# A change to a kernel

A Trainium2 kernel in Tile. Each change is traced through the code before it is run; then its result is given, and at the end why.

## The inputs

From the reference program:

~~~python
D_MODEL = 1024
BATCH = 1
SEQ = 256
DEPTH = 2
GRID_W = 64
CTX_LEN = 256
N_MIXERS = 3
N_POOL_LAYERS = len(range(0, DEPTH, N_MIXERS))
N_DIFF_LAYERS = len(range(1, DEPTH, N_MIXERS))
N_NAT_LAYERS = len(range(2, DEPTH, N_MIXERS))
D_FF = ((8 * D_MODEL // 3 + 255) // 256) * 256
N_MOD = 9
POOL_WINDOWS = (2, 4, 8, 16)
POOL_GROUPS = len(POOL_WINDOWS)
POOL_GW = D_MODEL // POOL_GROUPS
DIFF_HEADS = 8
DIFF_HD = D_MODEL // DIFF_HEADS // 2
NAT_HEADS = 16
NAT_HD = D_MODEL // NAT_HEADS
NAT_WIN_ROWS = 8
NAT_WIN_COLS = 16
ROPE_THETA = 10000.0
Q_BLOCK = 128
NORM_EPS = 1e-6
HEAD_DIM = 64
N_A_LAYERS = DEPTH // 2
N_B_LAYERS = DEPTH - N_A_LAYERS
MEM_LEN = 256
MEM_HEADS = 4
MEM_W = MEM_HEADS * HEAD_DIM
RWKV_HEADS = (D_MODEL - MEM_W) // HEAD_DIM
RWKV_W = RWKV_HEADS * HEAD_DIM
DECAY_LORA = 64
AAA_LORA = 64
GATE_LORA = 128
RWKV_SHIFT_W = 3 * RWKV_W + DECAY_LORA + AAA_LORA + GATE_LORA
A_IN_W = RWKV_SHIFT_W + MEM_W
DIL_GROUP_HEADS = 4
BLOCK = 128
def setup_inputs(seed=0):
    out = dict(first_inputs(seed))
    for name, value in second_inputs(seed + 1).items():
        if name != "x":
            out[name + "_2"] = value
    return out
def setup_inputs(seed=0):
    import zlib
    import numpy as np
    out = dict(_drawn_inputs(seed))
    spreads = {}
    factors = {'ffn_pre_norm_2': 4.526,
     'mix_norm_2': 3.098,
     'ffn_post_norm_2': 5.571,
     'mem_norm_2': 8.0,
     'mem_q_norm_2': 8.0,
     'mem_k_norm_2': 8.0,
     'a_w_up_2': 4.593,
     'a_a0_2': 3.288,
     'a_kk_scale_2': 51.008,
     'a_k_a_2': 5.88,
     'a_lnx_g_2': 26.386,
     'a_lnx_b_2': 53.551,
     'b_q_norm_2': 8.0,
     'kv_norm_2': 8.0,
     'kv_k_norm_2': 8.0,
     'rel_bias_2': 12.093}
    for name, (base, spread) in spreads.items():
        noise = np.random.default_rng([zlib.crc32(name.encode()), seed]).standard_normal(out[name].shape)
        drawn = base * np.exp(spread * noise) if base else spread * noise
        out[name] = __import__('jax').numpy.asarray(drawn.astype(out[name].dtype))
    for name, factor in factors.items():
        out[name] = (out[name] * factor).astype(out[name].dtype)
    return out
~~~

## The kernel

This version passes the check below. Parts that the changes do not touch are left out, as marked.

~~~python
import math
from contextlib import ExitStack
import concourse.bass as bass
import concourse.tile as tile
from concourse import mybir
from concourse._compat import with_exitstack
F32 = mybir.dt.float32
F32R = mybir.dt.float32r
I32 = mybir.dt.int32
AF = mybir.ActivationFunctionType
ALU = mybir.AluOpType
AX = mybir.AxisListType
PSUM = bass.MemoryType.PSUM
DRAM = bass.MemoryType.DRAM
D = 1024
NC = 8
T = 256
# ... lines 18 to 24 left out
NCONST = sum(w for _, w in CONSTS)
MAGIC = 0x5F3759DF
# ... lines 27 to 48 stand in the diff
        nc.sync.dma_start(out=t, in_=self.a["consts"])
# ... lines 50 to 52 left out
            o += w
# ... lines 54 to 60 stand in the diff
        return self.msp.tile([128, 512], F32, tag="ms", name=name)
    def sm(self, shape, name="sm", tag=None):
        return self.smp.tile(shape, F32, tag=tag or name, name=name)
    def wblk(self, src, n):
        nc = self.nc
        raw = self.rawp.tile([128, 2048], F32, tag="raw", name="raw")
        nc.sync.dma_start(out=raw[:, :n], in_=src)
        hi = self.whp.tile([128, 2048], F32R, tag="hi", name="whi")
        lo = self.wlp.tile([128, 2048], F32R, tag="lo", name="wlo")
        h = n // 2
        for s in (slice(0, h), slice(h, n)):
            nc.scalar.copy(out=hi[:, s], in_=raw[:, s])
            nc.vector.tensor_sub(lo[:, s], raw[:, s], hi[:, s].bitcast(F32))
# ... lines 74 to 79 left out
    def split(self, hi, lo, x):
        self.nc.scalar.copy(out=hi, in_=x)
        self.nc.vector.tensor_sub(lo, x, hi.bitcast(F32))
    def scaled_split(self, hi, lo, x, col):
        self.nc.scalar.mul(out=hi, in_=x, mul=col)
        self.nc.vector.scalar_tensor_tensor(out=lo, in0=x, scalar=col, in1=hi.bitcast(F32), op0=ALU.mult, op1=ALU.subtract)
    def rsqrt(self, out, v, n):
# ... lines 87 to 92 left out
        for i in range(3):
            o = out if i == 2 else y
# ... lines 95 to 110 stand in the diff
            nc.tensor.matmul(ps[:, t:t + 1], lhsT=acc[:, t * 128:(t + 1) * 128], rhs=self.ones[:, 0:1], start=True, stop=True)
        v = self.sm([128, 2], "st_v")
        nc.vector.tensor_scalar(out=v, in0=ps[:, 0:2], scalar1=1.0 / D, scalar2=EPS, op0=ALU.mult, op1=ALU.add)
        r = self.sm([128, 2], "st_r")
        self.rsqrt(r, v, 2)
        if not bc:
            return r, None
        dg = self.page(name="dg", n=256)
        for t in range(2):
            nc.vector.tensor_scalar(out=dg[:, t * 128:(t + 1) * 128], in0=self.ident, scalar1=r[:, t:t + 1], scalar2=None, op0=ALU.mult)
        pb = self.ms("rbp")
        nc.tensor.matmul(pb[:, 0:T], lhsT=self.ones, rhs=dg, start=True, stop=True)
# ... lines 123 to 134 stand in the diff
    def swiglu_in(self, w, j, k0, xh, xl, gh, gl, sl):
        nc = self.nc
        n = sl.stop - sl.start
        wh, wl = w
        pg, pu = self.mm("pg_"), self.mm("pu_")
        for g, ps in ((0, pg), (1, pu)):
            for k in range(NC):
                c = slice(k * 256 + g * 128, k * 256 + g * 128 + 128)
                self.mac3(ps[:, :n], wh[:, c], wl[:, c], xh[k][:, sl], xl[k][:, sl], k == 0, k == NC - 1)
        sg = self.page(name="sg")
        nc.scalar.activation(out=sg[:, :n], in_=pg[:, :n], func=AF.Silu)
        nc.vector.tensor_tensor(out=sg[:, :n], in0=sg[:, :n], in1=pu[:, :n], op=ALU.mult)
        nc.scalar.copy(out=gh[:, sl], in_=sg[:, :n])
        nc.vector.tensor_sub(gl[:, sl], sg[:, :n], gh[:, sl].bitcast(F32))
    def ffn_first(self, s, x, w_in, w_out, gm, streams, post, lead=3, tail=3, fill=()):
        nc = self.nc
        norm, xh, xl = x
        full = slice(0, T * len(streams))
        parts = [slice(c, c + T) for c in streams]
        for half in range(2):
            g = {}
            def w1(j):
                g[j] = self.page(F32R, "gh"), self.page(F32R, "gl")
                return self.wblk(w_in[half * HALF + j], 2048)
            j0 = 0
            if half == 0 and len(parts) > 1:
                ws = []
                for i, sl in enumerate(parts):
                    norm(i)
                    for j in range(lead):
                        if i == 0:
                            ws.append(w1(j))
                        self.swiglu_in(ws[j], j, 0, xh, xl, *g[j], sl)
                j0 = lead
# ... lines 169 to 177 stand in the diff
            def p2(d, w, sl):
                n = sl.stop - sl.start
                ps = self.mm("py")
                for k in range(HALF):
                    c = slice(k * 128, k * 128 + 128)
                    self.mac3(ps[:, :n], w[0][:, c], w[1][:, c], g[k][0][:, sl], g[k][1][:, sl], k == 0, k == HALF - 1)
# ... lines 184 to 192 stand in the diff
                for i, sl in enumerate(parts):
                    for d in range(cut, NC):
                        p2(d, ws[d - cut], sl)
                    post(i)
            elif half == 1:
                post(0)
    def ada_setup(self):
# ... lines 200 to 202 left out
        self.sc = self.cst.tile([128, NC, 32], F32, name="sc")
        nc.vector.memset(self.sc, 0.0)
        nc.scalar.activation(out=self.sc[:, :, 0:2], in_=cc, func=AF.Silu)
        self.mod = [self.cst.tile([128, 72, 2], F32, name=f"mod{l}") for l in range(2)]
    def ada_steps(self, l, r):
# ... lines 208 to 210 left out
        def step(k):
            if k == 0:
                box["ps"] = self.mm("adp")
            raw = self.rawp.tile([128, 2048], F32, tag="raw", name="raw")
            nc.sync.dma_start(out=raw[:, :ng * 512], in_=a["ada_w"][l, k * 128:(k + 1) * 128, r * 2048:r * 2048 + ng * 512])
            for j in range(ng):
                nc.tensor.matmul(box["ps"][32 * j:32 * j + 32, :], lhsT=self.sc[:, k, :], rhs=raw[:, j * 512:(j + 1) * 512],
                                 start=k == 0, stop=k == NC - 1, tile_position=(0, 32 * j))
            if k == NC - 1:
# ... lines 220 to 226 stand in the diff
                nc.vector.tensor_tensor(
                    out=self.mod[l][:, r * 16:r * 16 + ng * 4, :].rearrange("p (j q) s -> p j q s", q=4),
                    in0=pt[:, 0:4 * m].rearrange("p (q j t) -> p j q t", q=4, t=32)[:, :, :, 0:2],
                    in1=b.rearrange("p (j q o) -> p j q o", q=4, o=1).to_broadcast([128, ng, 4, 2]), op=ALU.add)
        return [lambda k=k: step(k) for k in range(NC)]
    def vec(self, name, i=0, n=1):
        o = VEC[name] + i
        return self.vecs[:, o:o + n]
# ... lines 235 to 237 left out
    def scale_cols(self, l, n, m, name):
        t = self.cst.tile([128, NC, 2], F32, name=name)
        g = self.vec("norm_g", (l * 3 + n) * 8, 8).rearrange("p (k o) -> p k o", o=1)
        self.nc.vector.scalar_tensor_tensor(out=t, in0=self.mod[l][:, m * 8:m * 8 + 8, :], scalar=1.0,
                                            in1=g.to_broadcast([128, NC, 2]), op0=ALU.add, op1=ALU.mult)
        return lambda k, i: t[:, k, i:i + 1]
    def gate_cols(self, l, m, name):
        t = self.cst.tile([128, NC, 2], F32, name=name)
        self.nc.vector.tensor_scalar(out=t, in0=self.mod[l][:, m * 8:m * 8 + 8, :], scalar1=0.5, scalar2=None, op0=ALU.mult)
# ... lines 247 to 253 stand in the diff
            p = self.page(name="pp", n=272)
# ... lines 255 to 261 stand in the diff
                o = self.page(name="pw", n=272)
                lo, hi = 8 - w // 2, 264 + w // 2 - 2 * half
                if 2 * half == w:
                    nc.vector.tensor_add(o[:, 8:264], cur[:, 8 - half:264 - half], cur[:, 8:264])
                else:
                    nc.vector.tensor_add(o[:, lo:hi], cur[:, lo:hi], cur[:, lo + half:hi + half])
                cur, half = o, 2 * half
# ... lines 269 to 273 left out
            self.split(*par[k], dd)
        for d in range(NC):
            g, e = d // 2, d % 2
            ps = self.mm("pps")
# ... lines 278 to 284 stand in the diff
        lam = self.sm([64, 2], "lam")
        dl = self.vec("diff_lam", 0, 4)
        for i in range(2):
            nc.vector.tensor_tensor(out=lam[:, i:i + 1], in0=dl[0:64, 2 * i:2 * i + 1], in1=dl[0:64, 2 * i + 1:2 * i + 2], op=ALU.mult)
        pl = self.ms("lamp")
# ... lines 290 to 292 left out
        nlam = self.cst.tile([128, 1], F32, name="nlam")
        nc.vector.tensor_sub(nlam, le[:, 1:2], le[:, 0:1])
        nc.vector.tensor_scalar(out=nlam, in0=nlam, scalar1=-LI, scalar2=None, op0=ALU.add)
        subg = self.cst.tile([128, 1], F32, name="subg")
        nc.vector.tensor_scalar(out=subg, in0=self.vec("diff_subln_g"), scalar1=1.0 - LI, scalar2=None, op0=ALU.mult)
# ... lines 298 to 304 stand in the diff
            nc.vector.tensor_tensor(out=x, in0=x, in1=self.cos, op=ALU.mult)
            nc.vector.tensor_add(out, x, t)
        def fm(ps, w, e, sl):
            for k in range(NC):
                c = slice(k * 256 + e * 128, k * 256 + e * 128 + 128)
                self.mac3(ps, w[0][:, c], w[1][:, c], xh[k][:, sl], xl[k][:, sl], k == 0, k == NC - 1)
        def tm(ps, w, t):
            for k in range(NC):
                c = slice(k * 256, k * 256 + 256)
                sl = slice(t * 128, t * 128 + 128)
                self.mac3(ps, xh[k][:, sl], xl[k][:, sl], w[0][:, c], w[1][:, c], k == 0, k == NC - 1)
        oh = [self.page(F32R, "oh") for _ in range(NC)]
        for b in range(4):
# ... lines 318 to 338 left out
            for e in range(2):
                ps = self.mm("pk")
                fm(ps[:, :T], wk, e, slice(T, 2 * T))
# ... lines 342 to 346 left out
            po = self.ms("po")
            l = self.sm([128, 4, 2], "al")
            for e in range(2):
                for t in range(2):
                    n = e * 2 + t
# ... lines 352 to 358 stand in the diff
                        nm = self.sm([128, 1], "anm")
# ... lines 360 to 363 left out
                    c = self.sm([128, 1], "ac")
# ... lines 365 to 371 stand in the diff
                    nc.scalar.copy(out=at, in_=pt)
# ... lines 373 to 384 left out
            nc.vector.tensor_scalar(out=f, in0=f, scalar1=1.0 / 128, scalar2=EPS, op0=ALU.mult, op1=ALU.add)
            self.rsqrt(f, f, 4)
            nc.vector.tensor_tensor(out=f, in0=f, in1=r0, op=ALU.mult)
# ... lines 388 to 394 stand in the diff
                o = oh[2 * b + e]
                self.scaled_split(o[:, 0:T], o[:, T:2 * T], pt[:, e * 256:e * 256 + 256], subg)
        for b in range(4):
            w = self.wblk(wo[b], 2048)
            for e in range(2):
                d = 2 * b + e
                ps = self.mm("pwo")
# ... lines 402 to 408 stand in the diff
            for f in steps:
                f()
        w_in = lambda l, n: a["ffn_w_in"][l * 2 + n]
        w_out = lambda l, n: a["ffn_w_out"][l * 2 + n]
# ... lines 413 to 429 stand in the diff
            self.ffn_first(s, (mod_norm(l, 0, 0, x, f"A{l}0"), *x), w_in(l, 0), w_out(l, 0), (l, 2), (0, T), post, fill=fill)
            run(fill)
            if l == 0:
# ... lines 433 to 436 left out
                A = self.scale_cols(0, 1, 4, "A01")
                co = self.cst.tile([128, NC, 2], F32, name="pco")
                nc.vector.tensor_tensor(out=co, in0=self.mod[0][:, 40:48, :],
                                        in1=self.vec("pool_scale", 0, 8).rearrange("p (k o) -> p k o", o=1).to_broadcast([128, NC, 2]), op=ALU.mult)
                def mix(i):
                    self.pool_stream(s, i, st[i][1], A, self.mcol(0, 3), lambda k, i: co[:, k, i:i + 1])
# ... lines 443 to 448 left out
                self.ffn_first(s, (norm, *x), w_in(0, 1), w_out(0, 1), (0, 8), (0, T), post, fill=nxt)
                run(nxt)
            else:
# ... lines 452 to 455 left out
                post(0)
# ... lines 457 to 469 stand in the diff
        for k in range(n):
            c = slice(k * wc + e * 128, k * wc + e * 128 + 128)
            self.mac3(ps, w[0][:, c], w[1][:, c], *x[k], k == 0, k == n - 1)
    def tm(self, ps, w, t, x):
        for k in range(NC):
            c = slice(k * 256, k * 256 + 256)
            xt = [q[:, t * 128:t * 128 + 128] for q in x[k]]
            self.mac3(ps, *xt, w[0][:, c], w[1][:, c], k == 0, k == NC - 1)
# ... lines 478 to 484 stand in the diff
            pg, pu = self.mm("pg_"), self.mm("pu_")
            self.fm(pg[:, :T], w, 0, x)
            self.fm(pu[:, :T], w, 1, x)
            m = self.page(name="sg")
            nc.vector.tensor_tensor(out=m[:, 0:T], in0=pg[:, :T], in1=rb, op=ALU.mult)
            nc.scalar.activation(out=m[:, 0:T], in_=m[:, 0:T], func=AF.Silu)
            nc.vector.tensor_tensor(out=m[:, T:2 * T], in0=pu[:, :T], in1=rb, op=ALU.mult)
            nc.vector.tensor_tensor(out=m[:, 0:T], in0=m[:, 0:T], in1=m[:, T:2 * T], op=ALU.mult)
            p = self.page(F32R, "g2")
            g.append((p[:, 0:T], p[:, T:2 * T]))
            self.split(*g[j], m[:, 0:T])
        for d in range(NC):
            ps = self.mm("py")
            for half in range(2):
                w = self.wblk(w_out[half * NC + d], HALF * 128)
# ... lines 500 to 506 stand in the diff
        for b in range(2 * nb):
# ... lines 508 to 518 left out
            nc.scalar.square(out=sq, in_=o)
            ss = self.sm([128, 8], "kss")
            nc.vector.reduce_sum(ss, sq.rearrange("p (h d) -> p h d", d=64), axis=AX.X)
            nc.vector.tensor_scalar(out=ss, in0=ss, scalar1=1.0 / 64, scalar2=EPS, op0=ALU.mult, op1=ALU.add)
# ... lines 523 to 529 stand in the diff
            kt = self.page(name="kvt")
            nc.scalar.copy(out=kt, in_=pt)
            ks.append(kt)
        return ks, vs
    def query(self, ps, gain, ss, i):
        nc = self.nc
        q = self.page(name="qz", n=256)
        nc.scalar.mul(out=q, in_=ps, mul=gain)
        sq = self.page(name="qs", n=256)
        nc.scalar.square(out=sq, in_=ps)
# ... lines 540 to 542 left out
    def query_scale(self, ss, r, n, name):
# ... lines 544 to 549 left out
        nc.vector.tensor_scalar(out=v, in0=v, scalar1=EPS, scalar2=None, op0=ALU.add)
# ... lines 551 to 555 left out
    def attend_out(self, po, l, out):
        nc = self.nc
        rl = self.sm([128, 8], "rl")
        nc.vector.reciprocal(rl, l)
# ... lines 560 to 566 stand in the diff
        for e in range(2):
            self.split(*out[e], pt[:, e * T:e * T + T])
    def mem_attention(self, q, sc, kv, out):
        nc = self.nc
        kt, v = kv[0][0], kv[1][0]
        po = self.ms("mpo")
# ... lines 573 to 579 stand in the diff
            nc.vector.reduce_max(mx, ps.rearrange("p (t k) -> p t k", t=2), axis=AX.X)
            nc.vector.scalar_tensor_tensor(out=mx, in0=mx, scalar=-1.0, in1=sc[:, :, h], op0=ALU.mult, op1=ALU.mult)
# ... lines 582 to 588 stand in the diff
            et = self.page(name="met")
            nc.scalar.copy(out=et, in_=pt)
# ... lines 591 to 595 left out
    def project_out(self, s, w, y, n):
        nc = self.nc
        for b in range(4):
            wb = self.wblk(w[b], n * 256)
            for e in range(2):
# ... lines 601 to 611 stand in the diff
        for i in range(3):
# ... lines 613 to 635 left out
        for q in range(3):
# ... lines 637 to 639 left out
            raw = {}
# ... lines 641 to 646 left out
        gain = self.query_gain("mem_q_norm", "mem_k_norm", 0)
        qz = [self.query(project(20 + e, wq)[:, :T], gain, sq3, e) for e in range(2)]
        sc = self.query_scale(sq3, r, 4, "mq")
        self.mem_attention(qz, sc, kv, y[6:8])
    def rwkv_pairs(self, q, raw, wa, gl, up, y):
        nc = self.nc
        mm = nc.tensor.matmul
# ... lines 654 to 669 left out
        pt = self.ms("rnt")
        for t in range(2):
            nc.tensor.transpose(pt[0:4, t * 128:t * 128 + 128], rn[:, t * 4:t * 4 + 4], self.ident)
        rt = self.page(name="rnr", n=256)
        nc.scalar.copy(out=rt[0:4, :], in_=pt[0:4, 0:T])
        AR, MN, NV, TQ, TOK, GB = {}, {}, {}, {}, {}, {}
        pc = self.sm([128, 2, 4], "pc")
# ... lines 677 to 683 stand in the diff
            for i, nm in ((0, 0), (1, 6)):
                nc.scalar.activation(out=sg[:, i * T:i * T + T], in_=pz[i][:, 0:T], func=AF.Exp, scale=-1.0, bias=self.nwa[:, nm + c:nm + c + 1])
            nc.vector.tensor_scalar(out=sg, in0=sg, scalar1=1.0, scalar2=None, op0=ALU.add)
            nc.vector.reciprocal(sg, sg)
            aa = sg[:, T:2 * T]
            cs = self.page(name="cs", n=256)
            nc.vector.tensor_tensor_scan(cs, self.smask, sg[:, 0:T], 0.0, ALU.mult, ALU.add)
# ... lines 691 to 696 left out
            pb = self.ms("rnb")
# ... lines 698 to 705 left out
            nc.vector.tensor_scalar(out=aa, in0=aa, scalar1=-1.0, scalar2=self.vec("a_k_a", c), op0=ALU.add, op1=ALU.mult)
            nc.vector.scalar_tensor_tensor(out=k0, in0=aa, scalar=1.0, in1=k0, op0=ALU.add, op1=ALU.mult)
# ... lines 708 to 720 stand in the diff
                        for h in H:
                            mm(p4[h, x, n, :], lhsT=lt(h, n), rhs=rh(h, n), start=True, stop=True)
                return ps, p4
            A = lambda h, n: ar[h, 0, n, :]
            R = lambda h, n: ar[h, 1, n, :]
            B = lambda h, n: bk[h, 0, n, :]
            K = lambda h, n: bk[h, 1, n, :]
            I = lambda h, n: self.ident[h, h]
            V = lambda h, n: v0[h, n * 64:n * 64 + 64]
            px, _ = grid((B, A), (A, B))
# ... lines 731 to 742 left out
            pm, _ = grid((K, A), (B, R))
            MN[e] = self.page(name="mn")
            o0, i1 = m8(MN[e], self.gmask, 2)
            i0, _ = m8(pm, self.gmask, 2)
            nc.vector.tensor_tensor(out=o0, in0=i0, in1=i1, op=ALU.mult)
            pn, _ = grid((K, R), (V, I))
            NV[e] = self.page(name="nv")
            nc.vector.tensor_tensor(out=v4(NV[e][:, 0:T]), in0=v4(pn[:, 0:T]), in1=self.gmask[:, 64:128].rearrange("p (o i) -> p o i", o=1).to_broadcast([128, 4, 64]), op=ALU.mult)
            nc.scalar.copy(out=NV[e][:, T:2 * T], in_=pn[:, T:2 * T])
            pk, _ = grid((B, I), (K, I))
# ... lines 753 to 755 left out
            NV[e] = NV[e].rearrange("p (x n i) -> p x n i", x=2, n=4)
# ... lines 757 to 763 stand in the diff
                z = self.page(name="z", n=256)
                nc.scalar.copy(out=z, in_=pz[:, 0:T])
                T_, Q_ = (lambda h, n: t4[h, 0, n, :]), (lambda h, n: t4[h, 1, n, :])
                Z_ = lambda h, n: v4(z)[h, n, :]
                w = T if lv == 5 else 2 * T
                pd, _ = grid((Q_, Z_), (Z_, Q_)) if lv < 5 else grid((Q_, Z_))
                nt = self.page(name="tq")
                nc.vector.tensor_tensor(out=nt[:, 0:w], in0=pd[:, 0:w], in1=tq[:, 0:w], op=ALU.add)
# ... lines 772 to 774 left out
        st = None
        for n in range(4):
            pw = self.ms("pw")
            p3 = pw[:, 0:128].rearrange("p (e i) -> p e i", e=2)
            for e in range(2):
                for h in H:
                    if st is not None:
                        mm(p3[h, e, :], lhsT=AR[e][h, 0, n, :], rhs=st[h, e, :], start=True, stop=False)
                    mm(p3[h, e, :], lhsT=MN[e][h, 0, n, :], rhs=NV[e][h, 1, n, :], start=st is None, stop=True)
            w = self.sm([128, 2, 64], "rw")
            nc.vector.tensor_copy(w, p3)
            pu = self.ms("pu")
            u3 = pu[:, 0:128].rearrange("p (e i) -> p e i", e=2)
            for e in range(2):
                for h in H:
                    mm(u3[h, e, :], lhsT=TQ[e][h, n, :], rhs=w[h, e, :], start=True, stop=True)
# ... lines 791 to 797 stand in the diff
                        mm(n3[h, e, :], lhsT=TOK[e][h, 0, n, :], rhs=u[h, e, :], start=True, stop=False)
                        mm(n3[h, e, :], lhsT=TOK[e][h, 1, n, :], rhs=NV[e][h, 1, n, :], start=False, stop=True)
                ns = self.sm([128, 2, 64], "rs")
# ... lines 801 to 807 stand in the diff
                    if st is not None:
                        mm(y3[h, e, :], lhsT=AR[e][h, 1, n, :], rhs=st[h, e, :], start=True, stop=False)
                    mm(y3[h, e, :], lhsT=MN[e][h, 1, n, :], rhs=u[h, e, :], start=st is None, stop=False)
                    mm(y3[h, e, :], lhsT=NV[e][h, 0, n, :], rhs=NV[e][h, 1, n, :], start=False, stop=True)
            nc.scalar.copy(out=yt[:, n], in_=y3)
            st = ns
# ... lines 814 to 817 left out
        bc = lambda t: t.rearrange("p (g o) -> p g o", o=1).to_broadcast([128, 8, 64])
        nc.vector.tensor_tensor(out=y8, in0=y8, in1=bc(mean), op=ALU.subtract)
        sq = self.page(name="ysq").rearrange("p (g i) -> p g i", g=8)
        nc.scalar.square(out=sq, in_=y8)
        var = self.sm([128, 8], "yvr")
        nc.vector.reduce_sum(var, sq, axis=AX.X)
# ... lines 824 to 830 stand in the diff
                    mm(pf[h, e * T + n * 64:e * T + n * 64 + 64], lhsT=yt[h, n, e, :], rhs=self.ident[h, h], start=True, stop=True)
        for e in range(2):
            c = 2 * q + e
            o = self.page(name="yo", n=256)
            nc.scalar.activation(out=o, in_=pf[:, e * T:e * T + T], func=AF.Identity, scale=self.vec("a_lnx_g", c), bias=self.vec("a_lnx_b", c))
            nc.vector.tensor_tensor(out=o, in0=o, in1=GB[e][:, T:2 * T], op=ALU.add)
            nc.vector.tensor_tensor(out=o, in0=o, in1=GB[e][:, 0:T], op=ALU.mult)
            self.split(*y[c], o)
    def memory_kv(self, l):
        nc = self.nc
        ms = [self.page(name="mem") for _ in range(4)]
        for i in range(4):
# ... lines 843 to 849 stand in the diff
        self.nc.vector.tensor_tensor(out=g, in0=self.vec(q, l), in1=self.vec(k, l), op=ALU.mult)
# ... lines 851 to 857 stand in the diff
# ... lines 858 to 863 left out
# ... lines 864 to 870 stand in the diff
        self.skew = self.drp.tile([12, 128, L], F32, name="skew")
        nc.sync.dma_start(out=self.skew, in_=ok[0:12, 0:L].rearrange("p (o l) -> p o l", o=1).to_broadcast([12, 128, L]))
# ... lines 873 to 879 stand in the diff
# ... lines 880 to 888 left out
        sc = self.query_scale(s3, r, 16, "dq")
        po = self.ms("dpo")
        l = self.sm([128, 8], "dl")
        flat = self.skew.rearrange("h c l -> (h c l)")
        for hh in range(4):
            bt = [self.page(name="bt", n=256) for _ in range(3)]
# ... lines 895 to 899 left out
            for t in range(2):
                n = 128 * (t + 1)
                ex = [self.page(name="dx", n=256) for _ in range(3)]
# ... lines 903 to 909 stand in the diff
# ... lines 910 to 916 left out
# ... lines 917 to 923 stand in the diff
                    nc.scalar.copy(out=et[:, 0:384], in_=pt[:, 0:384])
# ... lines 925 to 927 left out
        self.mem_attention(q[6:8], sc[:, :, 12:16], mkv, y[2:4])
    def second_block(self, s):
        a = self.a
        def parts(n):
            p = [self.page(F32R, "ym") for _ in range(n)]
            return [(t[:, 0:T], t[:, T:2 * T]) for t in p]
        g = lambda n, l: lambda k: self.vec(n, l * 8 + k)
# ... lines 935 to 949 left out
VECS = [("norm_g", 48), ("ada_b", 144), ("pool_scale", 8), ("final_g", 8), ("diff_subln_g", 1), ("diff_lam", 4),
# ... lines 951 to 958 left out
def model_kernel(ctx, tc, a, out):
    nc = tc.nc
# ... lines 961 to 975 stand in the diff
# ... lines 976 to 1050 left out
        lo, hi = np.clip(t - w // 2, 0, 255), np.clip(t - w // 2 + w - 1, 0, 255)
# ... lines 1052 to 1075 left out
~~~

## The check

Each version is built for the chip and then run in the instruction-level simulator with its race detector on. The run must end, and the outputs must be finite and agree with the reference within bounds. A version can fail by a data race, a semaphore race, a deadlock, NaN or inf, wrong values, a read of memory that it has not written, or a refusal by the build. The simulator fills memory that was never written with NaN and refuses most reads of bytes that still belong to an earlier tile. Tile gives a tile its slot at its first write; tiles of one tag take their slots in the order in which the code first writes them, while other ready work may be reordered; a deadlock over slots is found when the kernel is built. The race detector takes semaphore waits and drains, with what follows from them, as order. Queue order serves between TensorE's matmuls and transposes, except in the row-tile case below; on another engine it does not order a compute instruction's write after an earlier compute instruction's read, whatever the distance. It also counts as data races, when nothing orders them, two engines on one PSUM bank and 32-partition quadrant, reads included; two matmuls from different row tiles of one tiling mode into one bank and quadrant; and two Pool instructions in which different Q7 cores both read or both write the same 16 partitions, the cores being counted from each operand's start partition. A wait on an engine's compute instruction covers its earlier compute instructions. Most reads of SBUF or PSUM bytes last written under another tensor's name are refused, padding included.

## Change 1, to the kernel above

~~~diff
--- before.py
+++ after.py
@@ -27,22 +27,27 @@
 class Core:
     def __init__(self, ctx, tc, a):
         self.tc, self.nc, self.a = tc, tc.nc, a
-        p = lambda **k: ctx.enter_context(tc.tile_pool(**k))
-        self.cst = p(name="cst", bufs=1)
-        self.res = p(name="res", bufs=1)
-        self.rawp = p(name="rawp", bufs=2)
-        self.whp = p(name="whp", bufs=4)
-        self.wlp = p(name="wlp", bufs=4)
-        self.pgp = p(name="pgp", bufs=44)
-        self.smp = p(name="smp", bufs=3)
-        self.mmp = p(name="mmp", bufs=6, space=PSUM)
-        self.msp = p(name="msp", bufs=2, space=PSUM)
+        self.ctx, self.scope = ctx, None
+        self.cst = self.pool("cst", 1)
+        self.res = self.pool("res", 1)
+        self.smp = self.pool("smp", 2)
+        self.mmp = self.pool("mmp", 3, space=PSUM)
+        self.msp = self.pool("msp", 5, space=PSUM)
+        self.drp = self.pool("drp", 1, space=DRAM)
         nc = self.nc
         self.ones = self.cst.tile([128, 128], F32, name="ones")
         nc.vector.memset(self.ones, 1.0)
-        self.drp = p(name="drp", bufs=1, space=DRAM)
         self.magic = self.cst.tile([128, 1], I32, name="magic")
         nc.vector.memset(self.magic, MAGIC)
+    def pool(self, name, bufs, ctx=None, **k):
+        return (ctx or self.ctx).enter_context(self.tc.tile_pool(name=name, bufs=bufs, **k))
+    def stage(self, name, raw, w, full, half):
+        if self.scope is not None:
+            self.scope.close()
+        self.scope = ExitStack()
+        p = lambda n, b: self.pool(n + name, b, self.scope)
+        self.rawp, self.whp, self.wlp = p("rawp", raw), p("whp", w), p("wlp", w)
+        self.pgp, self.hpp = p("pgp", full), p("hpp", half)
     def load_consts(self):
         nc = self.nc
         t = self.cst.tile([128, NCONST], F32, name="consts")
@@ -54,7 +59,9 @@
         self.vecs = self.cst.tile([128, NV], F32, name="vecs")
         nc.sync.dma_start(out=self.vecs, in_=self.a["vecs"])
     def page(self, dt=F32, name="pg", n=512):
-        return self.pgp.tile([128, n], dt, tag="pg", name=name)
+        if n > 272:
+            return self.pgp.tile([128, n], dt, tag="pg", name=name)
+        return self.hpp.tile([128, n], dt, tag="hp", name=name)
     def mm(self, name="mm"):
         return self.mmp.tile([128, 512], F32, tag="mm", name=name)
     def ms(self, name="ms"):
@@ -95,16 +102,15 @@
             nc.vector.scalar_tensor_tensor(out=u, in0=y, scalar=-0.5, in1=y, op0=ALU.mult, op1=ALU.mult)
             nc.vector.tensor_tensor(out=u, in0=u, in1=v, op=ALU.mult)
             nc.vector.scalar_tensor_tensor(out=o, in0=u, scalar=1.5, in1=y, op0=ALU.add, op1=ALU.mult)
-    def stats(self, chunks, c0, name, bc=True):
+    def stats(self, x, bc=True):
         nc = self.nc
         acc = self.page(name="acc", n=256)
         for k in range(NC):
-            x = chunks[k][:, c0:c0 + T]
             if k == 0:
-                nc.scalar.square(out=acc, in_=x)
+                nc.scalar.square(out=acc, in_=x[k])
             else:
                 q = self.page(name="sq", n=256)
-                nc.scalar.square(out=q, in_=x)
+                nc.scalar.square(out=q, in_=x[k])
                 nc.vector.tensor_add(acc, acc, q)
         ps = self.ms("ssp")
         for t in range(2):
@@ -123,12 +129,12 @@
         rb = self.page(name="rb", n=256)
         nc.scalar.copy(out=rb, in_=pb[:, 0:T])
         return r, rb
-    def modulate(self, chunks, c0, rb, A, B, xh, xl):
+    def modulate(self, s, i, rb, A, B, xh, xl):
         nc = self.nc
         for k in range(NC):
-            sl = slice(c0, c0 + T)
+            sl = slice(i * T, i * T + T)
             h = self.page(name="h", n=256)
-            nc.vector.tensor_tensor(out=h, in0=chunks[k][:, sl], in1=rb, op=ALU.mult)
+            nc.vector.tensor_tensor(out=h, in0=s[k][i], in1=rb, op=ALU.mult)
             nc.vector.tensor_scalar(out=h, in0=h, scalar1=A(k), scalar2=B(k), op0=ALU.mult, op1=ALU.add)
             nc.scalar.copy(out=xh[k][:, sl], in_=h)
             nc.vector.tensor_sub(xl[k][:, sl], h, xh[k][:, sl].bitcast(F32))
@@ -169,9 +175,8 @@
             elif half == 0:
                 norm(0)
             for j in range(j0, HALF):
-                for _ in range(3):
-                    if fill:
-                        fill.pop(0)()
+                if fill:
+                    fill.pop(0)()
                 self.swiglu_in(w1(j), j, 0, xh, xl, *g[j], full)
             if half == 0:
                 gate = self.gate_cols(*gm, f"gate{gm[0]}{gm[1]}")
@@ -184,9 +189,11 @@
                 for i, q in enumerate(parts):
                     if q.start >= sl.start and q.stop <= sl.stop:
                         o = slice(q.start - sl.start, q.stop - sl.start)
-                        nc.vector.scalar_tensor_tensor(out=s[d][:, q], in0=ps[:, o], scalar=gate(d, i), in1=s[d][:, q], op0=ALU.mult, op1=ALU.add)
+                        nc.vector.scalar_tensor_tensor(out=s[d][i], in0=ps[:, o], scalar=gate(d, i), in1=s[d][i], op0=ALU.mult, op1=ALU.add)
             cut = NC - tail if half == 1 and len(parts) > 1 else NC
             for d in range(cut):
+                if fill:
+                    fill.pop(0)()
                 p2(d, self.wblk(w_out[half * NC + d], HALF * 128), full)
             if cut < NC:
                 ws = [self.wblk(w_out[half * NC + d], HALF * 128) for d in range(cut, NC)]
@@ -220,7 +227,7 @@
                 m = 32 * ng
                 row = self.page(name="adr")
                 nc.scalar.copy(out=row[:m, :], in_=box["ps"][:m, :])
-                pt = self.mm("adt")
+                pt = self.ms("adt")
                 for q in range(4):
                     nc.tensor.transpose(pt[:, q * m:(q + 1) * m], row[:m, q * 128:(q + 1) * 128], self.ident[:m, :m])
                 b = self.vec("ada_b", l * 72 + r * 16, ng * 4)
@@ -247,7 +254,6 @@
         return lambda k, i: t[:, k, i:i + 1]
     def pool_stream(self, s, i, rb, A, B, coef):
         nc = self.nc
-        c0 = i * T
         par = {}
         for k in range(NC):
             w = 2 << (k // 2)
@@ -255,7 +261,7 @@
             nc.gpsimd.memset(p[:, 0:8], 0.0)
             nc.gpsimd.memset(p[:, 264:272], 0.0)
             h = p[:, 8:264]
-            nc.vector.tensor_tensor(out=h, in0=s[k][:, c0:c0 + T], in1=rb, op=ALU.mult)
+            nc.vector.tensor_tensor(out=h, in0=s[k][i], in1=rb, op=ALU.mult)
             nc.vector.tensor_scalar(out=h, in0=h, scalar1=A(k, i), scalar2=B(k, i), op0=ALU.mult, op1=ALU.add)
             cur, half = p, 1
             while half < w:
@@ -278,7 +284,7 @@
             for q in range(2):
                 c = slice((g * 2 + q) * 256 + e * 128, (g * 2 + q) * 256 + e * 128 + 128)
                 self.mac3(ps[:, :T], self.pw[0][:, c], self.pw[1][:, c], *par[g * 2 + q], q == 0, q == 1)
-            nc.vector.scalar_tensor_tensor(out=s[d][:, c0:c0 + T], in0=ps[:, :T], scalar=coef(d, i), in1=s[d][:, c0:c0 + T], op0=ALU.mult, op1=ALU.add)
+            nc.vector.scalar_tensor_tensor(out=s[d][i], in0=ps[:, :T], scalar=coef(d, i), in1=s[d][i], op0=ALU.mult, op1=ALU.add)
     def diff_attention(self, s, xh, xl, norm1, wqkv, wo, gate):
         nc = self.nc
         LI = LAM_INIT
@@ -298,7 +304,7 @@
         def rope(out, ps):
             x = self.page(name="rx", n=256)
             nc.scalar.copy(out=x, in_=ps)
-            pr = self.mm("prot")
+            pr = self.ms("prot")
             nc.tensor.matmul(pr[:, :T], lhsT=self.perm, rhs=x, start=True, stop=True)
             t = self.page(name="rt", n=256)
             nc.vector.tensor_tensor(out=t, in0=pr[:, :T], in1=self.sin, op=ALU.mult)
@@ -352,7 +358,7 @@
                     mx = self.sm([128, 2], "amx")
                     ex = []
                     for j in range(2):
-                        ps = self.mm("psc")
+                        ps = self.ms("psc")
                         pr = slice(64 * j, 64 * j + 64)
                         nc.tensor.matmul(ps, lhsT=q[e][pr, t * 128:t * 128 + 128], rhs=kt[e][pr, :], start=True, stop=True)
                         nc.vector.reduce_max(mx[:, j:j + 1], ps, axis=AX.X)
@@ -365,7 +371,7 @@
                     nc.vector.reciprocal(c, l[:, n, 1:2])
                     nc.vector.scalar_tensor_tensor(out=c, in0=l[:, n, 0:1], scalar=c, in1=nlam, op0=ALU.mult, op1=ALU.mult)
                     nc.vector.scalar_tensor_tensor(out=ex[0], in0=ex[1], scalar=c, in1=ex[0], op0=ALU.mult, op1=ALU.add)
-                    pt = self.mm("pat")
+                    pt = self.ms("pat")
                     for m in range(4):
                         nc.tensor.transpose(pt[:, m * 128:m * 128 + 128], ex[0][:, m * 128:m * 128 + 128], self.ident)
                     at = self.page(name="at")
@@ -388,7 +394,7 @@
             on = self.page(name="on")
             for n in range(4):
                 nc.vector.tensor_scalar(out=on[:, n * 128:n * 128 + 128], in0=po[:, n * 128:n * 128 + 128], scalar1=f[:, n:n + 1], scalar2=None, op0=ALU.mult)
-            pt = self.mm("pot")
+            pt = self.ms("pot")
             for n in range(4):
                 nc.tensor.transpose(pt[:, n * 128:n * 128 + 128], on[:, n * 128:n * 128 + 128], self.ident)
             for e in range(2):
@@ -402,7 +408,7 @@
                 for k in range(NC):
                     c = slice(k * 256 + e * 128, k * 256 + e * 128 + 128)
                     self.mac3(ps[:, :T], w[0][:, c], w[1][:, c], oh[k][:, 0:T], oh[k][:, T:2 * T], k == 0, k == NC - 1)
-                nc.vector.scalar_tensor_tensor(out=s[d][:, 0:T], in0=ps[:, :T], scalar=gate(d, 0), in1=s[d][:, 0:T], op0=ALU.mult, op1=ALU.add)
+                nc.vector.scalar_tensor_tensor(out=s[d][0], in0=ps[:, :T], scalar=gate(d, 0), in1=s[d][0], op0=ALU.mult, op1=ALU.add)
     def first_block(self, s):
         nc, a = self.nc, self.a
         def run(steps):
@@ -413,17 +419,17 @@
         st = {}
         run(self.ada_steps(0, 0))
         for i in range(2):
-            st[i] = self.stats(s, i * T, "st")
+            st[i] = self.stats([t[i] for t in s])
         rest = [f for r in range(1, 5) for f in self.ada_steps(0, r)]
         nxt = [f for r in range(5) for f in self.ada_steps(1, r)]
         def mod_norm(l, n, m, x, name):
             A = self.scale_cols(l, n, m + 1, name)
             B = self.mcol(l, m)
-            return lambda i: self.modulate(s, i * T, st[i][1], lambda k: A(k, i), lambda k: B(k, i), *x)
+            return lambda i: self.modulate(s, i, st[i][1], lambda k: A(k, i), lambda k: B(k, i), *x)
         def parts():
             return [self.page(F32R, "xh") for _ in range(NC)], [self.page(F32R, "xl") for _ in range(NC)]
         def post(i):
-            st[i] = self.stats(s, i * T, "st")
+            st[i] = self.stats([t[i] for t in s])
         for l in range(2):
             fill = rest if l == 0 else []
             x = parts()
@@ -457,13 +463,13 @@
                 x = parts()
                 self.ffn_first(s, (mod_norm(1, 2, 6, x, "A12"), *x), w_in(1, 1), w_out(1, 1), (1, 8), (0,), post)
         for k in range(NC):
-            nc.vector.tensor_tensor(out=s[k][:, 0:T], in0=s[k][:, 0:T], in1=st[0][1], op=ALU.mult)
-            nc.vector.tensor_scalar(out=s[k][:, 0:T], in0=s[k][:, 0:T], scalar1=self.vec("final_g", k), scalar2=None, op0=ALU.mult)
+            nc.vector.tensor_tensor(out=s[k][0], in0=s[k][0], in1=st[0][1], op=ALU.mult)
+            nc.vector.tensor_scalar(out=s[k][0], in0=s[k][0], scalar1=self.vec("final_g", k), scalar2=None, op0=ALU.mult)
     def gained(self, s, gain):
         out = []
         for k in range(NC):
             p = self.page(F32R, "xg")
-            self.scaled_split(p[:, 0:T], p[:, T:2 * T], s[k][:, 0:T], gain(k))
+            self.scaled_split(p[:, 0:T], p[:, T:2 * T], s[k], gain(k))
             out.append((p[:, 0:T], p[:, T:2 * T]))
         return out
     def fm(self, ps, w, e, x, n=NC, wc=256):
@@ -478,7 +484,7 @@
     def ffn_second(self, s, gain, w_in, w_out, before=None):
         nc = self.nc
         x = self.gained(s, gain)
-        rb = self.stats(s, 0, "st2")[1]
+        rb = self.stats(s)[1]
         g = []
         for j in range(2 * HALF):
             w = self.wblk(w_in[j], 2048)
@@ -500,7 +506,7 @@
                 for k in range(HALF):
                     c = slice(k * 128, k * 128 + 128)
                     self.mac3(ps[:, :T], w[0][:, c], w[1][:, c], *g[half * HALF + k], half == 0 and k == 0, half == 1 and k == HALF - 1)
-            nc.vector.scalar_tensor_tensor(out=s[d][:, 0:T], in0=ps[:, :T], scalar=0.5, in1=s[d][:, 0:T], op0=ALU.mult, op1=ALU.add)
+            nc.vector.scalar_tensor_tensor(out=s[d], in0=ps[:, :T], scalar=0.5, in1=s[d], op0=ALU.mult, op1=ALU.add)
     def head_kv(self, x, r, w, nb):
         nc = self.nc
         ks, vs = [], []
@@ -523,7 +529,7 @@
             self.rsqrt(ss, ss, 8)
             nc.vector.tensor_tensor(out=o.rearrange("p (h d) -> p h d", d=64), in0=o.rearrange("p (h d) -> p h d", d=64),
                                     in1=ss.rearrange("p (h o) -> p h o", o=1).to_broadcast([128, 8, 64]), op=ALU.mult)
-            pt = self.mm("pkt")
+            pt = self.ms("pkt")
             for e in range(2):
                 for t in range(2):
                     nc.tensor.transpose(pt[:, e * T + t * 128:e * T + t * 128 + 128], o[:, t * T + e * 128:t * T + e * 128 + 128], self.ident)
@@ -560,7 +566,7 @@
         o = self.page(name="ao")
         nc.vector.tensor_tensor(out=o.rearrange("p (h d) -> p h d", d=64), in0=po.rearrange("p (h d) -> p h d", d=64),
                                 in1=rl.rearrange("p (h o) -> p h o", o=1).to_broadcast([128, 8, 64]), op=ALU.mult)
-        pt = self.mm("aot")
+        pt = self.ms("aot")
         for e in range(2):
             for t in range(2):
                 nc.tensor.transpose(pt[:, e * T + t * 128:e * T + t * 128 + 128], o[:, t * T + e * 128:t * T + e * 128 + 128], self.ident)
@@ -573,7 +579,7 @@
         l = self.sm([128, 8], "ml")
         for h in range(4):
             pr = slice(64 * (h % 2), 64 * (h % 2) + 64)
-            ps = self.mm("mps")
+            ps = self.ms("mps")
             for t in range(2):
                 nc.tensor.matmul(ps[:, t * T:t * T + T], lhsT=q[h // 2][pr, t * 128:t * 128 + 128], rhs=kt[pr, (h // 2) * T:(h // 2) * T + T], start=True, stop=True)
             mx = self.sm([128, 2], "mmx")
@@ -582,7 +588,7 @@
             ex = self.page(name="mex")
             for t in range(2):
                 nc.scalar.activation(out=ex[:, t * T:t * T + T], in_=ps[:, t * T:t * T + T], func=AF.Exp, bias=mx[:, t:t + 1], scale=sc[:, t, h:h + 1], accum_out=l[:, t * 4 + h:t * 4 + h + 1])
-            pt = self.mm("mpt")
+            pt = self.ms("mpt")
             for m in range(2):
                 for t in range(2):
                     nc.tensor.transpose(pt[:, m * T + t * 128:m * T + t * 128 + 128], ex[:, t * T + m * 128:t * T + m * 128 + 128], self.ident)
@@ -601,11 +607,11 @@
                 ps = self.mm("pwo")
                 self.fm(ps[:, :T], wb, e, y, n)
                 d = 2 * b + e
-                nc.vector.tensor_tensor(out=s[d][:, 0:T], in0=ps[:, :T], in1=s[d][:, 0:T], op=ALU.add)
+                nc.vector.tensor_tensor(out=s[d], in0=ps[:, :T], in1=s[d], op=ALU.add)
     def rwkv_mix(self, s, y):
         nc, a = self.nc, self.a
         x = self.gained(s, lambda k: self.vec("mix_norm", k))
-        r, rb = self.stats(s, 0, "stm")
+        r, rb = self.stats(s)
         self.nwa = self.sm([128, 12], "nwa")
         nc.vector.tensor_scalar(out=self.nwa, in0=self.vec("a_w0", 0, 12), scalar1=-1.0, scalar2=None, op0=ALU.mult)
         lora = [self.page(name="lora") for _ in range(3)]
@@ -677,7 +683,7 @@
         for e in range(2):
             c = 2 * q + e
             k0, r0, v0 = raw[c]
-            pz = [self.mm("pz") for _ in range(2)]
+            pz = [self.ms("pz") for _ in range(2)]
             for i in range(2):
                 mm(pz[i][:, 0:T], lhsT=up(c)[H[i], :], rhs=wa[H[i], :], start=True, stop=True)
             sg = self.page(name="sgm")
@@ -708,13 +714,13 @@
             nc.vector.tensor_tensor(out=bk[:, 1], in0=v4(k0), in1=v4(pinv), op=ALU.mult)
             nc.vector.scalar_tensor_tensor(out=k0, in0=r0, scalar=self.vec("a_r_k", c), in1=k0, op0=ALU.mult, op1=ALU.mult)
             GB[e] = self.page(name="gb")
-            pg = self.mm("pgb")
+            pg = self.ms("pgb")
             mm(pg[:, 0:T], lhsT=up(6 + c), rhs=gl, start=True, stop=True)
             mm(pg[:, T:2 * T], lhsT=self.blk, rhs=k0, start=True, stop=True)
             nc.scalar.copy(out=GB[e][:, 0:T], in_=pg[:, 0:T])
             nc.vector.tensor_tensor(out=GB[e][:, T:2 * T], in0=pg[:, T:2 * T], in1=v0, op=ALU.mult)
             def grid(*terms):
-                ps = self.mm("pgr")
+                ps = self.ms("pgr")
                 p4 = ps.rearrange("p (x n i) -> p x n i", x=2, n=4)
                 for x, (lt, rh) in enumerate(terms):
                     for n in range(4):
@@ -757,7 +763,7 @@
             TOK[e] = TOK[e].rearrange("p (x n i) -> p x n i", x=2, n=4)
             for lv in range(1, 6):
                 t4 = tq.rearrange("p (x n i) -> p x n i", x=2, n=4)
-                pz = self.mm("pzl")
+                pz = self.ms("pzl")
                 for n in range(4):
                     for h in H:
                         mm(v4(pz[:, 0:T])[h, n, :], lhsT=v4(nb[lv])[h, n, :], rhs=t4[h, 0, n, :], start=True, stop=True)
@@ -791,7 +797,7 @@
             u = self.sm([128, 2, 64], "ru")
             nc.vector.tensor_copy(u, u3)
             if n < 3:
-                pn = self.mm("psn")
+                pn = self.ms("psn")
                 n3 = pn[:, 0:128].rearrange("p (e i) -> p e i", e=2)
                 for e in range(2):
                     for h in H:
@@ -801,7 +807,7 @@
                 if st is not None:
                     nc.vector.tensor_tensor(out=ns, in0=n3, in1=st, op=ALU.add)
                 nc.vector.tensor_tensor(out=ns, in0=n3 if st is None else ns, in1=pc[:, :, n:n + 1].to_broadcast([128, 2, 64]), op=ALU.mult)
-            py = self.mm("pyy")
+            py = self.ms("pyy")
             y3 = py[:, 0:128].rearrange("p (e i) -> p e i", e=2)
             for e in range(2):
                 for h in H:
@@ -824,7 +830,7 @@
         nc.vector.tensor_scalar(out=var, in0=var, scalar1=1.0 / 64, scalar2=LNX_EPS, op0=ALU.mult, op1=ALU.add)
         self.rsqrt(var, var, 8)
         nc.vector.tensor_tensor(out=y8, in0=y8, in1=bc(var), op=ALU.mult)
-        pf = self.mm("pyf")
+        pf = self.ms("pyf")
         for e in range(2):
             for n in range(4):
                 for h in H:
@@ -843,7 +849,7 @@
             nc.sync.dma_start(out=ms[i], in_=self.a["mem"][:, 2 * i:2 * i + 2, :])
         mk = [ms[k // 2][:, (k % 2) * T:(k % 2) * T + T] for k in range(NC)]
         x = self.gained(mk, lambda k: self.vec("mem_norm", l * 8 + k))
-        r, _ = self.stats(mk, 0, "stk", bc=False)
+        r, _ = self.stats(mk, bc=False)
         return self.head_kv(x, r, self.a["mem_w_kv"][l], 1)
     def query_gain(self, q, k, l):
         g = self.sm([128, 1], "qg")
@@ -851,7 +857,7 @@
         return g
     def shared_kv(self, s):
         x = self.gained(s, lambda k: self.vec("kv_norm", k))
-        r, _ = self.stats(s, 0, "stv", bc=False)
+        r, _ = self.stats(s, bc=False)
         return self.head_kv(x, r, self.a["kv_w"], 3)
     def bias_setup(self):
         nc, a = self.nc, self.a
@@ -864,7 +870,7 @@
         nc.sync.dma_start(out=rel, in_=a["rel_bias"])
         nc.sync.dma_start(out=ok[0:12, 0:L], in_=a["okm"])
         nc.sync.dma_start(out=ng[0:12, 0:L], in_=a["ngm"])
-        ps = self.mm("pbias")
+        ps = self.ms("pbias")
         nc.tensor.matmul(ps[0:12, 0:384], lhsT=rel, rhs=oh[0:32, 0:384], start=True, stop=True)
         nc.vector.tensor_tensor(out=ok[0:12, 0:L], in0=ps[0:12, 0:L], in1=ok[0:12, 0:L], op=ALU.mult)
         nc.vector.tensor_tensor(out=ok[0:12, 0:L], in0=ok[0:12, 0:L], in1=ng[0:12, 0:L], op=ALU.add)
@@ -873,7 +879,7 @@
     def dil_mix(self, s, kv, y):
         nc, a = self.nc, self.a
         x = self.gained(s, lambda k: self.vec("mix_norm", 8 + k))
-        r, _ = self.stats(s, 0, "std", bc=False)
+        r, _ = self.stats(s, bc=False)
         mkv = self.memory_kv(1)
         ssq = self.ms("ssd")
         s3 = ssq[:, 0:32].rearrange("p (t n) -> p t n", t=2)
@@ -903,7 +909,7 @@
                 mx = self.sm([128, 3], "dmx")
                 for g in range(3):
                     c, pr = g * 2 + hh // 2, slice(64 * (hh % 2), 64 * (hh % 2) + 64)
-                    ps = self.mm("dps")
+                    ps = self.ms("dps")
                     nc.tensor.matmul(ps[:, 0:n], lhsT=q[c][pr, t * 128:t * 128 + 128], rhs=kv[0][g][pr, (hh // 2) * T:(hh // 2) * T + n], start=True, stop=True)
                     h = 4 * g + hh
                     nc.vector.scalar_tensor_tensor(out=ex[g][:, 0:n], in0=ps[:, 0:n], scalar=sc[:, t, h:h + 1], in1=bt[g][:, 256 - n:256], op0=ALU.mult, op1=ALU.add)
@@ -917,7 +923,7 @@
                 nc.vector.reduce_sum(l[:, t * 4 + hh:t * 4 + hh + 1], lg, axis=AX.X)
                 o = po[:, (t * 4 + hh) * 64:(t * 4 + hh) * 64 + 64]
                 for m in range(t + 1):
-                    pt = self.mm("dpt")
+                    pt = self.ms("dpt")
                     for g in range(3):
                         nc.tensor.transpose(pt[:, g * 128:g * 128 + 128], ex[g][:, m * 128:m * 128 + 128], self.ident)
                     et = self.page(name="det")
@@ -961,15 +967,20 @@
     with tc.manual_schedule(engines={mybir.EngineType.SP, mybir.EngineType.Pool}):
         c = Core(ctx, tc, a)
         c.load_consts()
-        st = c.res.tile([128, NC, 2 * T], F32, name="stream")
-        for i in range(2):
-            nc.sync.dma_start(out=st[:, :, i * T:i * T + T], in_=a["ctx" if i else "x"])
-        s = [st[:, k, :] for k in range(NC)]
+        sx = c.res.tile([128, NC, T], F32, name="sx")
+        c.stage("1", 2, 4, 40, 10)
+        sc = c.pool("sctx", 1, c.scope).tile([128, NC, T], F32, name="sc")
+        nc.sync.dma_start(out=sx, in_=a["x"])
+        nc.sync.dma_start(out=sc, in_=a["ctx"])
+        s = [(sx[:, k, :], sc[:, k, :]) for k in range(NC)]
         c.ada_setup()
         c.first_block(s)
+        s = [t[0] for t in s]
+        c.stage("2", 2, 3, 34, 46)
         c.second_block(s)
         for k in range(NC):
-            nc.sync.dma_start(out=out[:, k, :], in_=s[k][:, 0:T])
+            nc.sync.dma_start(out=out[:, k, :], in_=s[k])
+        c.scope.close()
 def _layout(i):
     import numpy as np
     def cols(v):
~~~

### Trace

1. Hunks in order.
- Core: `smp` 3→2, `mmp` 6→3, `msp` 2→5; `stage` opens `rawp`, `whp`, `wlp`, `pgp`, `hpp` per scope.
- `page`: n>272 takes tag `pg`, otherwise the new tag `hp`.
- `stats`, `modulate`, `p2`, `pool_stream`, the `pwo` add, `first_block`: `s[k][:, c0:c0+T]` becomes `s[k][i]`.
- `ffn_first`: one fill per j instead of three, plus one per d.
- `adt`, `prot`, `psc`, `pat`, `pot`, `pkt`, `aot`, `mps`, `mpt`, `pz`, `pgb`, `pgr`, `pzl`, `psn`, `pyy`, `pyf`, `pbias`, `dps`, `dpt`: tag `mm` to tag `ms`.
- Second block: `s[k][:, 0:T]` becomes `s[k]`.
- `model_kernel`: `sx` in `res`, `sc` in `sctx`; stage 1 = (2, 4, 40, 10), stage 2 = (2, 3, 34, 46).

2. PSUM total: 3 + 5 tiles of [128, 512] fp32. The Trainium skill, "PSUM — Partial Sum Buffer", gives 8 banks of 2 KiB per partition, so the total is unchanged and fits. Every moved tile keeps its shape and a bank of its own.

3. Indexing. Stage 1 has `s[k] = (sx[:, k, :], sc[:, k, :])`, so `s[k][i]` is [128, 256]. In `p2`, `i` enumerates `parts`: 0 and 1 for streams `(0, T)`, 0 alone for `(0,)`. After `s = [t[0] for t in s]`, `s[k]` is [128, 256], as `gained`, `stats` and the output DMA expect; `mk[k]` has the same width. `sx` and `sc` are DMA-written before the first `stats`. `sx` lives in `res`, outside the closed scope. No shape or name fault turns up here.

4. Is `mod` read before the slower fill writes it? D_FF = 2816 is 22 chunks of 128, so HALF = 11. `rest` holds r = 1..4, 32 steps. In half 0, `j0 = lead = 3`, so j = 3..10 pops 8 steps, all of r = 1. Its step k = 7 writes `mod[0][:, 16:32]` ahead of `swiglu_in` at j = 10. `gate_cols(0, 2)` then reads `mod[0][:, 16:24]`, which is written by that point. The d loop pops 8 (r = 2), half 1 pops 11, and `cut = 5` pops 5: 8+8+11+5 = 32, leaving the list empty. For `nxt`, 40 steps, 32 are popped and `run(nxt)` issues r = 4. The gate `(0, 8)` reads `mod[0]`, complete by then. The margin is zero steps, and the order holds.

5. Tag `mm` at 3 slots. `adp` is held over 8 fills while `swiglu_in` takes `pg_` and `pu_`: 3 live. Both are released by the Silu and the multiply into `sg`, neither of which needs an `mm` slot. The release of `adp` is `nc.scalar.copy(out=row[:m, :], ...)`, and `adt` now sits in `ms`. With `py` the count is 2. It fits exactly.

6. Tag `ms` at 5 slots. The old users ran with 2. In `diff_attention`: `po`, two `psc`, `pat` make 4 at most. In `mem_attention`: `mpo`, `mps`, `mpt`, 3 at most. In `rwkv_pairs`: two `pz`, and each printed grid is evacuated before the next. Lines 731–742 are left out. The printed users stay inside 5.

7. `smp` at 2. Tag `rs`: at n = 1, `st` and `ns` are live; at n = 2 the third `ns` needs the first slot, whose last reader is the `pyy` matmul of n = 1, earlier in the code. Tag `st_r` in `dil_mix`: its own `r` and the one in `memory_kv(1)`, 2 live. Both close. The tags inside `rsqrt` are left out.

8. Stage 1 pages. Tag `pg`: `xh` 8 + `xl` 8 + 22 `gh`/`gl` = 38, then `sg` or `adr` = 39 of 40. In half 1 the old `g` pages are freed by the `p2` matmuls of half 0. Tag `hp`: two `rb`, `acc`, `sq`, `dg`, `h`, and the chain `pp`, `pw`, under 10; the allocation of `par` is left out. Nothing printed overflows.

9. SBUF, per partition, without `cst` and `smp`. Before: 16384 + 65536 + 90112 + 16384 = 188416 B. Stage 1: 16384 + 65536 + 81920 + 10×1088 + 16384 = 191104 B. Stage 2: 16384 + 49152 + 69632 + 46×1056 + 8192 = 191936 B. Growth is at most 3520 B, reduced by a third of `smp`. `CONSTS` is left out, so the total cannot be formed.

10. Stage 2, tag `pg` at 34 slots, in `ffn_second`. `gained` takes 8 full pages `xg`, read by `self.fm(pg[:, :T], w, 0, x)` in every trip up to j = 21. Each trip takes `m = self.page(name="sg")` and `p = self.page(F32R, "g2")`. The `g2` pages are last read in the d loop, after all 22 trips. At j = 0: 8+1+1 = 10. At j = 21: 8+21+1+1 = 31. Alone this fits, leaving 3 slots for anything held across the call.

11. What is held across it? `shared_kv` returns `head_kv(x, r, self.a["kv_w"], 3)`, and `dil_mix` reads `kv[0][g]` for g = 0..2. Each key is `kt = self.page(name="kvt")`, n = 512: 3 `pg` slots. The values are 3 blocks of 256 columns by two token tiles; `mem_attention` takes `v = kv[1][0]` as one object per block, 512 floats per partition, above 272, so as pages they are 3 more `pg` slots. The page call for the values (lines 508–518) and the call order in `second_block` (lines 935–949) are left out. The printed lines show `kv` made outside `dil_mix` and passed in, whereas `memory_kv(1)` is called inside it. The inputs carry `ffn_pre_norm`, an FFN ahead of the mixer. With `kv` taken from the stream at the end of the A layer, 6 pages span that FFN.

12. The count with 14 fixed pages (8 `xg` + 6 `kv`). j = 10: 14+10+2 = 26. j = 18: 14+18+2 = 34, the last slot. j = 19: 14+19 = 33, `m` takes slot 34, and `p` needs a 35th. `m` is released only by `self.split(*g[j], m[:, 0:T])`, which writes `p`. The `xg` pages wait for j = 21, the `g2` pages for the d loop, the `kv` pages for `dil_mix`. No holder can release: a cycle over slots. The old pool had 44 slots for a peak of 37 plus `rb` and the `stats` scratch, which agrees with its passing. The 46 `hp` slots do not help, since all these pages have n = 512. With keys alone held, the peak would be 31+3 = 34 and would just fit; the value pages decide it.

13. `whp`/`wlp` at 3 in stage 2: `ffn_second` and `project_out` hold one `wblk` at a time. The weights of `rwkv_mix` are in lines left out. The printed uses are satisfied.

14. Weighing. Indexing, fill order, PSUM and the stage 1 pools close, several with no margin. The open fault is step 12: the cut of `pg` to 34 against a peak of 37 when shared keys and values span a 31-page FFN. It does not depend on the schedule and would be found at build time. Its premise, the span of `kv`, follows from the printed signatures and sizes but is not printed outright. A space refusal is possible but cannot be shown. The forecast is a deadlock over `pg` slots in stage 2.

Verdict before the run: it deadlocks (chance of passing: 24 in 100).

### Result

The version deadlocked.

~~~text
DeadlockException: Deadlock detected!
Tile g2_23695 (needed by I-23696, InstTensorCopy from kernel.py::88) is waiting for a slot of tag 'pg' of pool 'pgp2' (bufs=34); all of that tag's slots are held by g2_22441, g2_22507, g2_22573, g2_22639, g2_22705, g2_22771, g2_22837, g2_22903, g2_22969, g2_23035, g2_23101, g2_23167, g2_23233, g2_23299, g2_23365, g2_23431, g2_23497, g2_23563, g2_23629, kvt_21951, kvt_22037, kvt_22123, kvv_22182, kvv_22242, kvv_22302, sg_23690, xg_22305, xg_22308, xg_22311, xg_22314, xg_22317, xg_22320, xg_22323, xg_22326.
Tile whi_23917 (needed by I-23919, InstTensorCopy from kernel.py::79) is waiting for a slot of tag 'hi' of pool 'whp2' (bufs=3); all of that tag's slots are held by whi_23766, whi_23833, whi_23874.
Tile pu__23773 (needed by I-23798, InstMatmult from kernel.py::84) is waiting for a slot of tag 'mm' of pool 'mmp' (bufs=3); all of that tag's slots are held by pg__23706, pg__23772, pu__23707.
Tile raw_23999 (needed by I-24000, InstDMACopy from kernel.py::74) is waiting for a slot of tag 'raw' (without tag= or offset=, a tile's tag is its name) of pool 'rawp2' (bufs=2); all of that tag's slots are held by raw_23915, raw_23956.
If the tiles on a line above must be live at the same time, raise bufs= for their tag or give some of them another tag.
  line 1082, in kernel: with tile.TileContext(nc) as tc:
~~~

## Trying a fix

Step 12 found this: `g2_23695` is the twentieth `g2`, and the 34 holders of `pgp2` are 19 `g2`, 8 `xg`, 3 `kvt`, 3 `kvv` and `sg_23690`. The `whi`, `pu_` and `raw` lines follow. The repair must take at least three pages off `pg`.

~~~diff
--- before.py
+++ after.py
@@ -497,6 +497,10 @@
             nc.vector.tensor_tensor(out=m[:, T:2 * T], in0=pu[:, :T], in1=rb, op=ALU.mult)
             nc.vector.tensor_tensor(out=m[:, 0:T], in0=m[:, 0:T], in1=m[:, T:2 * T], op=ALU.mult)
-            p = self.page(F32R, "g2")
-            g.append((p[:, 0:T], p[:, T:2 * T]))
+            if j < HALF:
+                p = self.page(F32R, "g2")
+                g.append((p[:, 0:T], p[:, T:2 * T]))
+            else:
+                p = [self.page(F32R, "g2", 256) for _ in range(2)]
+                g.append((p[0][:, 0:T], p[1][:, 0:T]))
             self.split(*g[j], m[:, 0:T])
         for d in range(NC):
~~~

With `kv` held, `pg` peaks at 14 + 11 + 1 = 26 of 34. The other eleven trips take 22 `hp` slots, beside `rb` and the `stats` scratch, of 46. Pool sizes, and so the SBUF total, do not change. The earlier mixer's code already got its slots. What remains is `dil_mix`, partly left out, the unknown total with `cst`, and faults that only a run can show. These risks weigh less than the slack gained. Chance of passing: 77 in 100.

The patched version passed the check.

The check confirms the cure, with every pool size kept; the patched version was not run on a chip. It gives up 22 `hp` slots during `ffn_second`. "at least three pages" is false: the peak is 36 against 34, so two suffice. The `pu_` line does not merely "follow": it closes the cycle. "already got its slots" rests on left-out lines. Another place is `stage`'s 34.

## Why change 1 failed

A tile holds its slot until its last use, so the live tiles of a tag cannot exceed `bufs`; the code and the message agree with this rule. In code order the demand peaks at j = 20, with 36 pages for `c.stage("2", 2, 3, 34, 46)`.

The wait on `mm` closes the cycle: the last reads of `xg` are the `pu_` matmuls of j = 21. They need a slot that `pg_` and `pu_` of j = 20 hold, and the readers of those two write an `sg` page that comes after the waiting `g2` in tag `pg`.

The loop passed before because `pgp` had `bufs=44` for those 36 pages plus scratch.

On a chip. The build stops while the instructions are being ordered, so no program exists and nothing reaches a chip.

The trace in hindsight. Step 12 decided it. The peaks in steps 10, 12 and 14 are one too high: at j = 21 the last reads of `xg` come before the first writes of `m` and `p`, so the peak in code order is at j = 20, 30 without `kv` and 36 with it, not 31 and 37. Step 5 counted `mm` in the first block only and missed its part in this cycle.

Step 11 inferred from left-out lines that the values are 3 full pages and that `kv` spans the FFN; the `kvt` and `kvv` holders confirm both. Steps 6, 7, 8 and 13 also rested on left-out lines (the evacuation of `px` and `pk`, the `rsqrt` tags, `par`, the `rwkv_mix` weights). The patched version keeps every slot count of the change, which settles them for the check. The space refusal left open in step 14 is absent too, since the patched version passes with the totals of both stages unchanged.

To carry over. When a pool's `bufs` is cut or one tag is split into two, count the peak of live tiles per tag in code order, wherever it falls; here it falls near the end of the loop over `j`. Where the peak passes `bufs`, see whether a holder's last reads can still run before the waiting write; here the three `mm` slots kept them from it. Include tiles that a caller made earlier and reads only after the call, such as the shared keys and values here.
